# A change to a kernel

A Trainium2 kernel in Tile. Each change is traced through the code before it is run; then its result is given, and at the end why.

## The inputs

From the reference program:

~~~python
D_MODEL = 2048
BATCH = 1
SEQ = 256
DEPTH = 2
LRU_WIDTH = D_MODEL // 2
LRU_HEADS = 4
LRU_BLOCK = LRU_WIDTH // LRU_HEADS
CONV_WIDTH = 4
LRU_C = 8.0
HGRN_WIDTH = D_MODEL // 2
HGRN_EXPAND = 128
HGRN_HEADS = HGRN_WIDTH // HGRN_EXPAND
HGRN_HEAD_V = HGRN_WIDTH // HGRN_HEADS
HGRN_CHUNK = 64
ATTN_HEADS = 16
HEAD_DIM = D_MODEL // ATTN_HEADS
ROPE_DIM = HEAD_DIM // 4
ROPE_THETA = 500000.0
DILATED_GROUPS = ((128, 1), (512, 4), (2048, 16))
DSWA_BLOCK = 128
D_FF = 4 * D_MODEL
NORM_EPS = 1e-6
N_EVEN = (DEPTH + 1) // 2
N_ODD = DEPTH // 2
IN_SPLITS = (LRU_WIDTH, 2 * LRU_WIDTH, 2 * LRU_WIDTH + HGRN_WIDTH,
             2 * LRU_WIDTH + 2 * HGRN_WIDTH, 2 * LRU_WIDTH + 3 * HGRN_WIDTH)
IN_COLS = 2 * LRU_WIDTH + 4 * HGRN_WIDTH
kernel_name = 'hybrid_rglru_hgrn2_dilated_swa'
F32 = jnp.float32
~~~

The reference program's inputs, by name, type and shape:

~~~text
x: float32 [1, 256, 2048]
positions: int32 [1, 256]
norm_mix: float32 [2, 2048]
norm_mlp: float32 [2, 2048]
final_norm: float32 [2048]
rec_w_in: float32 [1, 2048, 6144]
rec_conv_w: float32 [1, 4, 1024]
rec_conv_b: float32 [1, 1024]
lru_w_a: float32 [1, 4, 256, 256]
lru_b_a: float32 [1, 1024]
lru_w_i: float32 [1, 4, 256, 256]
lru_b_i: float32 [1, 1024]
lru_lambda: float32 [1, 1024]
hgrn_lb_logits: float32 [3, 1024]
hgrn_g_norm: float32 [1, 1024]
rec_w_out: float32 [1, 2048, 2048]
attn_w_qkv: float32 [1, 2048, 6144]
attn_w_o: float32 [1, 2048, 2048]
mlp_w1: float32 [2, 2048, 8192]
mlp_w2: float32 [2, 8192, 2048]
~~~

## The kernel

This version passes the check below. Parts that the changes do not touch are left out, as marked.

~~~python
import math
from contextlib import ExitStack
import numpy as np
import concourse.bass as bass
import concourse.tile as tile
from concourse import mybir
from concourse._compat import with_exitstack
F32 = mybir.dt.float32
F32R = mybir.dt.float32r
BF16 = mybir.dt.bfloat16
I32 = mybir.dt.int32
I8 = mybir.dt.int8
AF = mybir.ActivationFunctionType
OP = mybir.AluOpType
AX = mybir.AxisListType
PSUM = bass.MemoryType.PSUM
P = 128
S = 256
D = 2048
KB = D // P
EPS = 1e-6
LEVELS = (1, 2, 4, 8, 16)
NLEV = len(LEVELS)
COLS = {}
# ... lines 25 to 30 left out
NCOL = _at
TC_ID, TC_LNC, TC_FREQ, TC_SIGN = 0, 128, 512, 513
NTAB = 514
@with_exitstack
def trunk_kernel(ctx, tc, x, xtok, cols, tab, masks, pos, fin, w_in, w_gate, w_out, w_qkv, w_o, w1, w2, out):
    nc = tc.nc
    pool = lambda name, bufs=1, **kw: ctx.enter_context(tc.tile_pool(name=name, bufs=bufs, **kw))
    cst = pool("cst")
    act = pool("act")
    wraw = pool("wraw", 3)
    whi = pool("whi", 3)
    wlo = pool("wlo", 3)
    tmp = pool("tmp", 2)
    mixers = ExitStack()
    pmm = pool("pmm", 3, space=PSUM)
    psc = pool("psc", 1, space=PSUM)
    stream = lambda: tc.high_priority(offset=PRIO)
    urgent = lambda: tc.high_priority(offset=URGENT)
    V, A, T = nc.vector, nc.scalar, nc.tensor
    xall = act.tile([P, KB * S], F32, name="xall")
    xin = xall.rearrange("p (k s) -> p k s", s=S)
    xres = xall.rearrange("p (j d) -> p j d", j=2)
    bufa = act.tile([P, KB, 2 * S], F32R, name="bufa")
    bufb = act.tile([P, KB, 2 * S], F32R, name="bufb")
    units = []
    made = {}
    order_of = lambda src: ORDERS[0 if src is w1 else 2 if src is w_o else 1]
    def plan2(src, i):
        for what, u in order_of(src):
            units.append((src, None if u is None else i + u, what, i))
    where = {"x": (w_in, lambda i: i, 1), "y": (w_in, lambda i: 8 + i, 1), "g": (w_gate, lambda i: i, 1),
             "v": (w_in, lambda i: 16 + 16 * i, 4), "h": (w_in, lambda i: 20 + i // 4 * 16 + i % 4 * 3, 3)}
    for step in ORDER.split():
        src, first, n = where[step[0]]
        units.extend((src, first(int(step[1])) + i) for i in range(n))
    units.extend((w_out, 4 * n + g) for n in range(4) for g in (2, 3, 0, 1))
    for layer in range(2):
        if layer:
            for v, heads in ((0, 24), (32, 8)):
                plan2(w_qkv, v)
                units.extend((w_qkv, v + 8 + i) for i in range(heads))
            plan2(w_o, 0)
            units.extend((w_o, 8 + i) for i in range(8))
        for q in range(4):
            for src in (w1, w2):
                for n in range(0, 4, 2):
                    plan2(src, layer * 64 + q * 16 + 4 * n)
    at = [0, 0]
    class Weights:
        def __init__(self, raw, step=2048):
            self.raw = raw
            self.hi = whi.tile([P, 2048], F32R, name="hi")
            self.lo = wlo.tile([P, 2048], F32R, name="lo")
            for at in range(0, 2048, step) if step else ():
                self.split(at, step)
        def split(self, at, n):
            h, l = self.part(at, n)
            w = self.raw[:, at:at + n]
            A.copy(h, w)
            V.tensor_tensor(l, w, h.bitcast(F32), OP.subtract)
        def part(self, at, n):
            return self.hi[:, at:at + n], self.lo[:, at:at + n]
    def fetch():
# ... lines 94 to 96 left out
        at[0] += 1
        src, i = units[u][:2]
        with stream():
            if len(units[u]) > 2:
                combine(u, *units[u])
                return
            r = wraw.tile([P, 2048], F32, name="raw")
            nc.sync.dma_start(r, src[i])
            made[u] = Weights(r, 1024)
    held = {}
    def combine(u, src, i, what, i0):
        def load(name, j, home=wraw):
            held[name] = home.tile([P, 2048], F32, name="raw" if home is wraw else name)
            nc.sync.dma_start(held[name], src[j])
        def add(to, x, y):
            V.tensor_tensor(held[to], held[x], held[y], OP.add)
        if what == "a":
            load("t1", i0 + 4, both)
            load("a", i)
            held["s"] = both.tile([P, 2048], F32, name="s")
            add("s", "a", "t1")
        elif what in ("n", "d"):
            load(what, i)
        ahead = units[u + 1][2:3] if u + 1 < len(units) else ()
        if ahead == ("t2",):
            load("c", i0 + 5)
            nc.gpsimd.dma_start(held["t1"], src[i0 + 5], accum_op=OP.add)
            add("s", "s", "c")
        made[u] = Weights(held[{"t1": "s", "t2": "s", "t3": "t1", "t4": "s"}.get(what, what)])
        if what == "c":
            nc.gpsimd.dma_start(held["s"], src[i0 + 1], accum_op=OP.add)
    def fetch_first():
        for u in range(4):
            at[0] += 1
            r = wraw.tile([P, 2048], F32, name="raw")
            src, i = units[u]
            n = (4, 2, 1, 1)[u]
            for m in range(n):
                ks = slice(4 * u + m * 4 // n, 4 * u + (m + 1) * 4 // n)
                ws = slice(m * 2048 // n, (m + 1) * 2048 // n)
                nc.sync.dma_start(xin[:, ks], x[:, ks])
                nc.sync.dma_start(r[:, ws], src[i][:, ws])
                if m == 0 and n > 1:
                    made[u] = Weights(r, 0)
                for k in range(ks.start, ks.stop):
                    split_to(bufa[:, k], xin[:, k], col("nmix0", k))
                if n > 1:
                    made[u].split(m * 2048 // n, 2048 // n)
                else:
                    made[u] = Weights(r, 1024)
    def unit(src, i):
        u = at[1]
        assert units[u][0] is src and units[u][1] in (None, i), (u, i)
        at[1] += 1
        if u + 2 >= at[0]:
            fetch()
        return made.pop(u)
    chain = []
    def mm(*args, **kw):
        chain[:] = [after(T.matmul(*args, **kw), chain)]
    def turn(out_, in_):
        chain[:] = [after(T.transpose(out_, in_, ident), chain)]
    later, turns = [], []
    def flush(due=None):
        todo = later[:due]
        del later[:due]
        for f in todo:
            f()
    def turn_some(age=2):
        for t in turns:
            t[0] += 1
        for _ in range(2):
            if turns and turns[0][0] >= age:
                turns.pop(0)[1]()
    def after(ins, names):
        ins = getattr(ins, "ins", ins)
        for n in names:
            tc.add_manual_dep(ins, n, NOSYNC, reason="order on one engine")
        return ins.name
    tables = {AF.Exp: 0, AF.Tanh: 0, AF.Sigmoid: 1, AF.Sqrt: 2, AF.Sin: 3}
    luts = {"kind": None, "now": [], "before": []}
    spare = cst.tile([P, 1], F32, name="spare")
    def lut(out_, in_, func, **kw):
        i = A.activation(out_, in_, func, **kw)
        if luts["kind"] != tables[func]:
            luts.update(kind=tables[func], before=luts["now"], now=[])
        luts["now"].append(after(i, luts["now"][:1] or luts["before"]))
    def cross(p, w, jobs, parts="hl"):
        for part in parts:
            for blk, mov, first, last in jobs:
                h, l = w.part(blk * P, P)
                if part == "h":
                    mm(p, h, mov, start=first, stop=False, skip_group_check=True)
                else:
                    mm(p[:, S:], l, mov[:, :S], start=False, stop=last, skip_group_check=True)
    def direct(p, w, jobs):
        p = p[:, :S]
        for blk, mov, first, last in jobs:
            h, l = w.part(blk * P, P)
            mm(p, h, mov[:, :S], start=first, stop=False)
            mm(p, h, mov[:, S:], start=False, stop=False)
            mm(p, l, mov[:, :S], start=False, stop=last)
    HA, XA, YA = direct, direct, direct
    def split_to(dst, src, gain=None):
        if gain is None:
            h, l = dst[..., :S], dst[..., S:]
            A.copy(h, src)
            V.tensor_tensor(l, src, h.bitcast(F32), OP.subtract)
        else:
            A.activation(dst[:, :S], src, AF.Copy, scale=gain)
            V.scalar_tensor_tensor(dst[:, S:], src, gain, dst[:, :S].bitcast(F32),
                                   op0=OP.mult, op1=OP.subtract)
    c_ = cst.tile([P, NCOL], F32, name="c_")
    col = lambda n, i=0, w=1: c_[:, COLS[n][0] + i:COLS[n][0] + i + w]
    ones = cst.tile([P, P], F32, name="ones")
    V.memset(ones, 1.0)
    lut(spare, ones[:, :1], AF.Exp)
    warm = psc.tile([P, P], F32, name="po", bufs=1)
    for _ in range(WARM):
        T.matmul(warm, ones, ones, start=True, stop=True)
    with tc.high_priority():
        nc.scalar.dma_start(c_, cols)
        fetch_first()
    tab_ = cst.tile([P, NTAB], F32, name="tab_")
    nc.sync.dma_start(tab_, tab)
    msk = cst.tile([P, NLEV, P], I8, name="msk")
    nc.sync.dma_start(msk, masks)
    ident = tab_[:, TC_ID:TC_ID + P]
    lnc = tab_[:, TC_LNC:TC_LNC + 384]
    epsc = cst.tile([P, 1], F32, name="epsc")
    V.memset(epsc, EPS)
    one = ones[:, :1]
    class FirstNorm:
        def __init__(self):
            self.ss, self.n = [], 0
        def add(self, blk):
            self.n += 1
            q = wk.tile([P, S], F32, name="t1", bufs=2)
            A.activation(q, blk, AF.Square)
            if self.n == 1:
                self.ss.append(wk.tile([P, S], F32, name="q", bufs=1))
                V.tensor_copy(self.ss[0], q)
            elif self.n < KB:
                V.tensor_tensor(self.ss[0], self.ss[0], q, OP.add)
            else:
                self.ss.append(q)
        def mean(self):
            p = psc.tile([P, 512], F32, name="pt", bufs=1)
            for j in range(2):
                for i, q in enumerate(self.ss):
                    T.matmul(p[:, 2 * j:2 * j + 1], q[:, j * P:j * P + P], one, start=i == 0, stop=i == 1)
            m = tmp.tile([P, 2], F32, name="nm2", bufs=2)
            V.tensor_scalar(m, p[:, 0:4:2], 1.0 / D, EPS, op0=OP.mult, op1=OP.add)
            return m
    class Norm:
        def __init__(self):
            self.ss = tmp.tile([P, 2, 4], F32, name="ss", bufs=2)
        def add(self, j, n):
            q = tmp.tile([P, S], F32, name="z").bitcast(BF16)
            A.activation(q, xres[:, j, n * 512:n * 512 + 512], AF.Square, accum_out=self.ss[:, j, n:n + 1])
        def mean(self):
            m = tmp.tile([P, 2], F32, name="nm2", bufs=2)
            V.tensor_reduce(m, self.ss, AX.X, OP.add)
            V.tensor_scalar(m, m, 1.0 / D, EPS, op0=OP.mult, op1=OP.add)
            return m
        def inv_mean(self):
            m = self.mean()
            V.reciprocal(m, m)
            return m
    def over_tokens(r, turn=lambda o, i: T.transpose(o, i, ident)):
        p = psc.tile([P, 512], F32, name="pt", bufs=1)
        for j in range(2):
            turn(p[:, j * P:j * P + P], r[:, j:j + 1].to_broadcast([P, P]))
        return p[:, :S]
    def rstd(nrm):
        r = tmp.tile([P, 2], F32, name="nr2", bufs=2)
        rsqrt(r, nrm.mean(), 2)
        return r
    def rsqrt(r, v, n):
        t = tmp.tile([P, n], F32, name=f"rs{n}", bufs=2)
        V.tensor_scalar(t.bitcast(I32), v.bitcast(I32), 1, None, op0=OP.logical_shift_right)
        V.tensor_scalar(r.bitcast(I32), t.bitcast(I32), -1.0, float(0x5F3759DF), op0=OP.mult, op1=OP.add)
        for _ in range(3):
            V.tensor_tensor(t, r, r, OP.mult)
            V.scalar_tensor_tensor(t, t, -0.5, v, op0=OP.mult, op1=OP.mult)
            V.scalar_tensor_tensor(r, t, 1.5, r, op0=OP.add, op1=OP.mult)
    def tokens(src, i0, mov, kgs=(0, 1, 2, 3), by_k=False):
        ks = PAIRED if src is w_o else range(KB)
        ps = [pmm.tile([P, 512], F32, name="p") for _ in range(2)]
        for g in kgs:
# ... lines 287 to 289 left out
            for j, i in order:
# ... lines 291 to 293 left out
                xl = mov[:, k, S + j * P:S + j * P + P]
                first, last = g == kgs[0] and i == 0, g == kgs[-1] and i == 3
                mm(ps[j], xh, h, start=first, stop=False)
                mm(ps[j], xh, l, start=False, stop=False)
# ... lines 298 to 300 left out
    def tokens_group(src, i0, rt=None, by_k=False, kgs=(0, 1, 2, 3)):
        ps = tokens(src, i0, bufa, kgs, by_k)
        v = vgs.tile([P, 2, 512], F32, name="vg")
        with urgent():
            for j in range(2):
                A.activation(v[:, j], ps[j], AF.Copy, scale=1.0 if rt is None else rt[:, j:j + 1])
        return v
    def project(src, i, mov, acc=None):
        w = unit(src, i)
        p = pmm.tile([P, 512], F32, name="p")
        jobs = [(k, mov[:, k], k == 0, k == KB - 1) for k in range(KB)]
        (acc or cross)(p, w, jobs)
        return p
    vgs = mixers.enter_context(tc.tile_pool(name="vgs", bufs=1))
    wk = mixers.enter_context(tc.tile_pool(name="wk", bufs=2))
# ... lines 316 to 319 left out
    rs = tmp.tile([P, S], F32, name="nr", bufs=1)
    A.copy(rs, over_tokens(rt))
    nc.sync.dma_start(xres, xtok)
    sp = cst.tile([P, 8], F32, name="sp")
    lam = col("lam", 0, 8)
    e1 = cst.tile([P, 8], F32, name="e1")
    e2 = cst.tile([P, 8], F32, name="e2")
    e3 = cst.tile([P, 8], F32, name="e3")
# ... lines 328 to 340 left out
    sp8 = cst.tile([P, 8], F32, name="sp8")
    V.tensor_scalar(sp8, sp, -8.0, None, op0=OP.mult)
    sp4 = cst.tile([P, 8], F32, name="sp4")
    V.tensor_scalar(sp4, sp, -4.0, None, op0=OP.mult)
    lb = cst.tile([P, 8], F32, name="lb")
    omlb = cst.tile([P, 8], F32, name="omlb")
    ex = cst.tile([P, 24], F32, name="ex")
# ... lines 348 to 358 left out
    def scaled(p, z, acc=None):
        with urgent():
            if acc is direct:
                V.tensor_tensor(z, p[:, :S], rs, OP.mult)
            else:
                t = wk.tile([P, S], F32, name="t1", bufs=2)
                A.copy(t, p[:, S:])
                V.tensor_tensor(z, p[:, :S], t, OP.add)
                V.tensor_tensor(z, z, rs, OP.mult)
    def normed(p, name, bufs=2, acc=None):
        z = wk.tile([P, S], F32, name=name, bufs=bufs)
        scaled(p, z, acc)
        return z
    def halves(t, c, second):
        return t.rearrange("p (n two c) -> p n two c", two=2, c=c)[:, :, int(second), :]
    def hgrn_v(i):
        v = tokens_group(w_in, 16 + i * 16, rt if i else None, by_k=not i)
        if not i:
            for j in range(2):
                A.activation(v[:, j], v[:, j], AF.Copy, scale=rt[:, j:j + 1])
        return v
    def hgrn(hd, vg):
        u0 = 16 + (hd // 4) * 16 + 4 + (hd % 4) * 3
        oml = omlb[:, hd:hd + 1]
        qk = wk.tile([P, 2 * S], F32, name="qk", bufs=3)
# ... lines 384 to 390 left out
        f = wk.tile([P, S], F32, name="f", bufs=3)
# ... lines 392 to 394 left out
        pd = psc.tile([P, 2, P], F32, name="pd", bufs=1)
# ... lines 396 to 398 left out
        st = wk.tile([P, 3, P], F32, name="st", bufs=3)
# ... lines 400 to 404 left out
        while c <= 128:
            pl = psc.tile([P, 2, 64], F32, name="pl", bufs=2)
            if c == 128:
                plf = pl.rearrange("p j c -> p (j c)")
                T.matmul(plf, kq[:, :P], qp[:, P:], start=True, stop=True)
                A.copy(st[:, 2], plf)
                break
            for j in range(2):
                js = slice(j * P, j * P + P)
                T.matmul(pl[:, j], kq[:, js], halves(qp[:, js], c, True), start=True, stop=True)
            if c <= 16:
                lv = LEVELS.index(c)
                V.copy_predicated(halves(stf, c, True), msk[:, lv].rearrange("p (n c) -> p n c", c=c),
                                  pl.rearrange("p j (n c) -> p (j n) c", c=c))
            elif c == 32:
                for n in range(2):
                    ps_ = slice(64 * n, 64 * n + 32)
                    A.copy(st[ps_, :2, 64 * n + 32:64 * n + 64], pl[ps_, :, 32 * n:32 * n + 32])
            else:
                A.copy(st[:64, :2, 64:], pl[:64])
            n = S // (2 * c)
            tt = tot.rearrange("p (n two) -> p n two", two=2)
# ... lines 427 to 431 left out
            nt = wk.tile([P, n], F32, name=f"tot{n}", bufs=2)
            V.tensor_tensor(nt, tt[:, :, 0], tt[:, :, 1], OP.mult)
            tot = nt
            c *= 2
        vs = slice((hd % 4) * P, (hd % 4) * P + P)
        po = psc.tile([P, 2, P], F32, name="po", bufs=1)
        T.matmul(po[:, 0], st[:, 0], vg[:, 0, vs], start=True, stop=True)
        T.matmul(po[:, 1], st[:, 2], vg[:, 0, vs], start=True, stop=False)
        T.matmul(po[:, 1], st[:, 1], vg[:, 1, vs], start=False, stop=True)
        o = wk.tile([P, 2, P], F32, name="ho", bufs=2)
        hs = wk.tile([P, 2], F32, name="hs", bufs=2)
        for j in range(2):
            A.activation(o[:, j], po[:, j], AF.Square, accum_out=hs[:, j:j + 1])
        V.tensor_scalar(hs, hs, 1.0 / P, EPS, op0=OP.mult, op1=OP.add)
        hr = wk.tile([P, 2], F32, name="hr", bufs=2)
        rsqrt(hr, hs, 2)
        for j in range(2):
            A.activation(o[:, j], po[:, j], AF.Copy, scale=hr[:, j:j + 1])
        pt = psc.tile([P, 2, P], F32, name="pt", bufs=1)
        for j in range(2):
            T.transpose(pt[:, j], o[:, j], ident)
        p = project(w_in, u0 + 2, bufa, HA)
        z = normed(p, "hz", 4, HA)
        g = wk.tile([P, S], F32, name="g", bufs=2)
        lut(g, z, AF.Sigmoid)
        V.scalar_tensor_tensor(g, z, col("gn", hd), g, op0=OP.mult, op1=OP.mult)
        V.tensor_tensor(g, pt.rearrange("p j c -> p (j c)"), g, OP.mult)
        split_to(bufb[:, 8 + hd], g)
    xc = wk.tile([P, 8, S], F32, name="xc", bufs=1)
    def lru_in(b):
        p = project(w_in, b, bufa, XA)
        xp = wk.tile([P, S + 4], F32, name="xp", bufs=1)
        V.memset(xp[:, :4], 0.0)
        scaled(p, xp[:, 4:], XA)
        A.activation(xc[:, b], xp[:, 4:], AF.Identity, bias=col("conv_b", b), scale=col("conv_w", 24 + b))
        for i in range(3):
            V.scalar_tensor_tensor(xc[:, b], xp[:, 1 + i:1 + i + S], col("conv_w", 8 * i + b), xc[:, b],
                                   op0=OP.mult, op1=OP.add)
        split_to(bufb[:, b], xc[:, b])
    def lru_gates(gp):
        w = unit(w_gate, gp)
        gr = wk.tile([P, 4, S], F32, name="gr", bufs=1)
        gi = wk.tile([P, 4, S], F32, name="gi", bufs=1)
        for m in range(4):
            b = 4 * gp + m
            for gate, (g, bname) in enumerate(((gr, "b_a"), (gi, "b_i"))):
                p = pmm.tile([P, 512], F32, name="p")
                direct(p, w, [(gate * 8 + 2 * m + k, bufb[:, (b // 2) * 2 + k], k == 0, k == 1)
                              for k in range(2)])
                with urgent():
                    lut(g[:, m], p[:, :S], AF.Sigmoid, bias=col(bname, b))
        for m in range(4):
# ... lines 484 to 494 left out
    def lru_out(b):
        p = project(w_in, 8 + b, bufa, YA)
        y = tmp.tile([P, S], F32, name="z")
        scaled(p, y, YA)
        q = wk.tile([P, S], F32, name="q", bufs=1)
        A.activation(q, y, AF.Square, scale=math.sqrt(0.044715))
        V.scalar_tensor_tensor(q, q, 1.0, y, op0=OP.add, op1=OP.mult)
        lut(q, q, AF.Sigmoid, scale=2.0 * math.sqrt(2.0 / math.pi))
        V.tensor_tensor(y, y, q, OP.mult)
        V.tensor_tensor(y, y, xc[:, b], OP.mult)
        split_to(bufb[:, b], y)
    vgroups = {}
    for step in ORDER.split():
        i = int(step[1])
        if step[0] == "v":
            vgroups[i] = hgrn_v(i)
        elif step[0] == "h":
            hgrn(i, vgroups[i // 4])
        else:
            {"x": lru_in, "y": lru_out, "g": lru_gates}[step[0]](i)
    mixers.close()
    pairs = ExitStack()
    def open_pairs(layer):
        pool_ = pairs.enter_context(tc.tile_pool(name=f"pair{layer}", bufs=1))
        return pool_, pool_.tile([P, 4, 2, 512], F32R, name="formh")
    def part_forms(f, k, m, at, src):
        hi, lo = (f[:, k:k + m, h].rearrange("p m (f c) -> p m f c", f=4)[:, :, at] for h in range(2))
        A.copy(hi, src)
        V.tensor_tensor(lo, src, hi.bitcast(F32), OP.subtract)
    def combos(s1, s2, s3, s4, a11, a21, a12, a22):
        V.tensor_tensor(s1, a21, a22, OP.subtract)
        V.tensor_tensor(s3, a11, a21, OP.subtract)
        V.tensor_tensor(s2, s1, a11, OP.subtract)
        V.tensor_tensor(s4, a12, s2, OP.add)
    both = ctx.enter_context(tc.tile_pool(name="both", bufs=1))
    formx = both.tile([P, 4, 2, 512], F32R, name="formx")
    pair, formh = open_pairs(0)
    def add_res(ps, n, nrm, scale=None):
        at = slice(n * 512, n * 512 + 512)
        with urgent():
            for j in range(2):
                V.scalar_tensor_tensor(xres[:, j, at], ps[j], 1.0 if scale is None else scale[:, j:j + 1],
                                       xres[:, j, at], op0=OP.mult, op1=OP.add)
                if nrm:
                    nrm.add(j, n)
    def to_features(n, gname, forms=None):
        def work(half):
            k = 4 * n + 2 * half
            with urgent():
                p = psc.tile([P, 2, S], F32, name="pl", bufs=2)
                for j in range(2):
                    for i in range(2):
                        turn(p[:, i, j * P:j * P + P], xres[:, j, (k + i) * P:(k + i) * P + P])
                if forms is None:
                    for i in range(2):
                        split_to(bufa[:, k + i], p[:, i], col(gname, k + i))
                    return
                z = pair.tile([P, 2, 2, P], F32, name="y4" if half else "y21")
                for i in range(2):
                    A.activation(z[:, i], p[:, i].rearrange("p (j c) -> p j c", j=2), AF.Copy, scale=col(gname, k + i))
                split_to(bufa[:, k:k + 2], z.rearrange("p i j c -> p i (j c)"))
                a11, a21, a12, a22 = (z[:, i, j] for i in range(2) for j in range(2))
                combos(a22, a11, a21, a12, a11, a21, a12, a22)
                part_forms(forms, k // 2, 1, slice(0, 4), z.rearrange("p i j (one c) -> p one (i j) c", one=1))
        turns.extend([-half if forms else 0, lambda half=half: work(half)] for half in range(2))
    def out_project(src, gname, kgs, ns=range(4), nrm=None):
        nrm = nrm or Norm()
        for n in ns:
            add_res(tokens(src, 4 * n, bufb, kgs), n, nrm)
            to_features(n, gname, formx if n < 2 else None)
        return nrm
    nrm = out_project(w_out, "nmlp0", (2, 3, 0, 1))
    def blocks(src, i0, n0, mov, forms, events, final):
        plain = lambda j, k: (mov[:, k, j * P:j * P + P], mov[:, k, S + j * P:S + j * P + P])
        form = lambda f, k: (forms[:, k, 0, f * P:f * P + P], forms[:, k, 1, f * P:f * P + P])
        side = {"a": lambda i: plain(0, 2 * i), "d": lambda i: plain(0, 2 * i + 1), "t4": lambda i: plain(1, 2 * i + 1),
                "t1": lambda i: form(3, i), "t2": lambda i: form(0, i), "t3": lambda i: form(1, i),
                "c": lambda i: form(2, i)}
        alpha, delta, gamma = (pmm.tile([P, 512], F32, name="p") for _ in range(3))
        beta = psc.tile([P, 512], F32, name="pt" if src is w_qkv and i0 else "po" if n0 else "pd", bufs=1)
        bank = {"a": beta, "t1": psc.tile([P, 512], F32, name="po", bufs=1) if src is w_o else alpha, "t2": beta, "c": alpha, "t3": beta, "d": gamma, "t4": beta}
        sums = {(0, 0): gamma, (0, 1): beta, (1, 0): alpha, (1, 1): delta}
        opened = []
        def times(bank, w, get):
            for i in range(4):
                h, l = w.part(i * 512, 512)
                xh, xl = get(i)
                mm(bank, xh, h, start=not any(b is bank for b in opened), stop=False, skip_group_check=True)
                opened.append(bank)
                mm(bank, xh, l, start=False, stop=False, skip_group_check=True)
                mm(bank, xl, h, start=False, stop=i == 3, skip_group_check=True)
        plains, done = [0, 0], []
        for what, u in order_of(src):
            w = unit(src, None if u is None else i0 + 4 * n0 + u)
            due = len(later)
            done.append(what)
            if what != "n":
                times(bank[what], w, side[what])
                if what in events:
                    events[what](bank[what])
                elif what == "c" and plains[1] == 2:
                    final(1, 0, alpha)
            else:
                n, g = divmod(u, 4)
                plains[n] += 1
                for j in (1, 0) if n else (0, 1):
                    times(sums[n, j], w, lambda i, j=j, g=g: plain(j, 4 * g + i))
                    if plains[n] == 2 and (n, j, "c" in done) != (1, 0, False):
                        final(n, j, sums[n, j])
                flush(due)
            turn_some()
    def to_h(n, tiles):
        def work():
            ps = []
            for y in tiles:
                ps.append(psc.tile([P, 4, P], F32, name="pl", bufs=2))
                for i in range(4):
                    turn(ps[-1][:, i], y[:, i * P:i * P + P])
            with urgent():
                for j, p in enumerate(ps):
                    h = bufb[:, 4 * n:4 * n + 4, j * P:j * P + P]
                    A.copy(h, p)
                    V.tensor_tensor(bufb[:, 4 * n:4 * n + 4, S + j * P:S + j * P + P], p, h.bitcast(F32), OP.subtract)
                if n < 2:
# ... lines 619 to 624 left out
                    for v, at in ((z, slice(1, 4, 2)), (t, slice(0, 4, 2))):
                        part_forms(formh, 2 * n, 2, at, v.rearrange("p (m two) c -> p m two c", two=2))
        later.append(work)
    def first(i0, n0):
        keep, tiles = {}, {}
        def hold(name, copy, bufs=1):
            def event(bank):
                with urgent():
                    keep[name] = pair.tile([P, 512], F32, name=name, bufs=bufs)
                    copy(keep[name], bank)
            return event
        def relu2(n, j, y, src):
            A.activation(y, src, AF.Relu)
            A.activation(y, y, AF.Square)
            tiles[n, j] = y
            if (n, 1 - j) in tiles:
                to_h(n0 + n, (tiles[n, 0], tiles[n, 1]))
        def u3(bank):
            with urgent():
                y = keep["y4"]
                V.tensor_tensor(y, y, bank, OP.subtract)
                V.tensor_tensor(y, keep["delta"], y, OP.add)
                relu2(1, 1, y, y)
        def final(n, j, bank):
            with urgent():
                if (n, j) == (1, 1):
                    keep["delta"] = bank
                elif (n, j) == (0, 1):
                    y = pair.tile([P, 512], F32, name="y21")
                    relu2(0, 1, y, bank)
                else:
                    y = keep["y2" if n else "y1"]
                    V.tensor_tensor(y, bank, y, OP.subtract if n else OP.add)
                    relu2(n, j, y, y)
        blocks(w1, i0, n0, bufa, formx, {"a": hold("y1", A.copy, 2), "t1": hold("y4", V.tensor_copy), "t2": hold("y2", A.copy),
                                             "t3": u3}, final)
    def second(i0, n0, nrm, r2, r2n, done, gains=None, src=w2, forms=None):
        def to_x(bank, j, n, r, last):
            at = slice(n * 512, n * 512 + 512)
            with urgent():
                V.scalar_tensor_tensor(xres[:, j, at], bank, r if isinstance(r, float) else r[:, j:j + 1],
                                       xres[:, j, at], op0=OP.mult, op1=OP.add)
                if nrm and last:
                    nrm.add(j, n)
        def e5(bank):
            to_x(bank, 1, n0 + 1, r2, False)
            if src is w_o:
                to_x(bank, 0, n0 + 1, r2, False)
        def u2(bank):
            to_x(bank, 0, n0 + 1, r2n, False)
            if gains:
                gains()
        def u3(bank):
            to_x(bank, 1, n0 + 1, r2n, True)
            done(n0 + 1)
        blocks(src, i0, n0, bufb, forms or formh,
               {"a": lambda b: to_x(b, 0, n0, r2, False), "t1": e5, "t2": u2, "t3": u3},
               lambda n, j, b: to_x(b, j, n0 + n, r2, (n, j) != (1, 1)))
        done(n0)
    def mlp(layer, nrm, nxt, gname):
        fing = []
        def gains():
            for n, name in enumerate(("y1", "y1", "y2", "y4")):
                fing.append(pair.tile([P, 512], F32, name=name, bufs=2 if n < 2 else 1))
                nc.gpsimd.dma_start(fing[n], bass.AP(tensor=fin.tensor, offset=fin.offset + 512 * n,
                                                     ap=[[0, P], [1, 512]]))
        r2 = nrm.inv_mean()
        r2n = tmp.tile([P, 2], F32, name="r2n", bufs=2)
        V.tensor_scalar(r2n, r2, -1.0, None, op0=OP.mult)
        if not gname:
            lut(spare, epsc, AF.Sqrt)
        for q in range(4):
            ends = nxt if q == 3 else None
            def done(n):
                if ends is None:
                    return
                if gname:
                    to_features(n, gname, formx if n < 2 else None)
                elif n != LAST:
                    def gain(n=n, at=slice(n * 512, n * 512 + 512)):
                        for j in range(2):
                            V.tensor_tensor(xres[:, j, at], xres[:, j, at], fing[n], OP.mult)
                    if n < 2:
                        turns.append([-3, gain])
                    else:
                        with urgent():
                            gain()
            for n in (0, 2):
                first(layer * 64 + q * 16, n)
            for n in (0, 2):
                second(layer * 64 + q * 16, n, ends, r2, r2n, done, gains if ends and not gname and not n else None)
        return fing
    nx1 = Norm()
    mlp(0, nrm, nx1, "nmix1")
    pairs.close()
    vgs = mixers.enter_context(tc.tile_pool(name="vgs1", bufs=1))
    wk = mixers.enter_context(tc.tile_pool(name="wk2", bufs=2))
    angles = {}
    swap = [(i + 16) % 32 for i in range(32)]
    def rotary():
        ppi = wk.tile([32, S], I32, name="ra", bufs=2)
        nc.gpsimd.dma_start(ppi, bass.AP(tensor=pos.tensor, offset=pos.offset, ap=[[0, 32], [1, S]]))
        ang = wk.tile([32, S], F32, name="rb", bufs=2)
        cosT = wk.tile([32, S], F32, name="cosT", bufs=1)
        sinT = wk.tile([32, S], F32, name="sinT", bufs=1)
        after(V.tensor_copy(ang, ppi), lastv)
        V.tensor_scalar(ang, ang, tab_[:32, TC_FREQ:TC_FREQ + 1], None, op0=OP.mult)
        MAGIC = 12582912.0
        V.tensor_scalar(cosT, ang, 1.0 / (2.0 * math.pi), None, op0=OP.mult)
        V.tensor_scalar(cosT, cosT, MAGIC, None, op0=OP.add)
        V.tensor_scalar(cosT, cosT, MAGIC, None, op0=OP.subtract)
        rest = 2.0 * math.pi
        for bits in (5, 13, 21, None):
            part = rest if bits is None else math.floor(rest * 2.0 ** bits) / 2.0 ** bits
            rest -= part
            V.scalar_tensor_tensor(ang, cosT, -part, ang, op0=OP.mult, op1=OP.add)
        PI = float(np.nextafter(np.float32(math.pi), np.float32(0)))
        V.tensor_scalar(cosT, ang, math.pi / 2, None, op0=OP.add)
        V.tensor_scalar(sinT, cosT, math.pi, -2.0 * math.pi, op0=OP.is_gt, op1=OP.mult)
        V.tensor_tensor(cosT, cosT, sinT, OP.add)
        V.tensor_scalar(cosT, cosT, PI, -PI, op0=OP.min, op1=OP.max)
        V.tensor_scalar(sinT, ang, PI, -PI, op0=OP.min, op1=OP.max)
        lut(cosT, cosT, AF.Sin)
        lut(sinT, sinT, AF.Sin)
        V.tensor_scalar(sinT, sinT, tab_[:32, TC_SIGN:TC_SIGN + 1], None, op0=OP.mult)
        angles.update(cos=cosT, sin=sinT)
    def rope(t):
        a = wk.tile([32, S], F32, name="ra", bufs=2)
        b = wk.tile([32, S], F32, name="rb", bufs=2)
        V.stream_shuffle(a, t[:32], swap)
        V.tensor_tensor(b, t[:32], angles["cos"], OP.mult)
        V.tensor_tensor(a, a, angles["sin"], OP.mult)
        V.tensor_tensor(t[:32], a, b, OP.add)
    def scores(u0):
        p = project(w_qkv, u0, bufa)
        q = normed(p, "hz", 3)
        rope(q)
        p = project(w_qkv, u0 + 1, bufa)
        k = normed(p, "hz", 3)
        rope(k)
        ps_ = psc.tile([P, 384], F32, name="pl", bufs=2)
        T.matmul(ps_[:, :P], q[:, :P], k[:, :P], start=True, stop=True)
        T.matmul(ps_[:, P:], q[:, P:], k, start=True, stop=True)
        s = wk.tile([P, 384], F32, name="as", bufs=2)
        V.scalar_tensor_tensor(s, ps_, P ** -0.5, lnc, op0=OP.mult, op1=OP.add)
        nm = wk.tile([P, 2], F32, name="nm", bufs=2)
        ll = wk.tile([P, 2], F32, name="ll", bufs=2)
        for j, sl in enumerate((slice(0, P), slice(P, 384))):
            V.tensor_reduce(nm[:, j:j + 1], s[:, sl], AX.X, OP.max, negate=True)
            lut(s[:, sl], s[:, sl], AF.Exp, bias=nm[:, j:j + 1], accum_out=ll[:, j:j + 1])
        V.reciprocal(ll, ll)
        for j, sl in enumerate((slice(0, P), slice(P, 384))):
            V.tensor_scalar(s[:, sl], s[:, sl], ll[:, j:j + 1], None, op0=OP.mult)
        pt = psc.tile([P, 384], F32, name="pd", bufs=1)
        for j in range(3):
            T.transpose(pt[:, j * P:j * P + P], s[:, j * P:j * P + P], ident)
        st = wk.tile([P, 384], F32, name="pT", bufs=4)
        A.copy(st, pt)
        return st
    def mix(hd, st, vg, bank="po", bufs=1):
        vs = slice((hd % 8) * P, (hd % 8) * P + P)
        po = psc.tile([P, S], F32, name=bank, bufs=bufs)
        T.matmul(po, vg[:, 0, vs], st[:, :S], start=True, stop=False, skip_group_check=True)
        T.matmul(po[:, P:], vg[:, 1, vs], st[:, S:], start=False, stop=True, skip_group_check=True)
        split_to(bufb[:, hd], po)
    with urgent():
        rt = rstd(nx1)
    lastv = []
    def values(i0):
        v = vgs.tile([P, 2, 2, 512], F32, name="vg")
        def hold(n, j, copy):
            def event(bank):
                with urgent():
                    copy(v[:, j, n], bank)
            return event
        def add(n, j, *args, scale=True):
            with urgent():
                lastv[:] = [after(V.tensor_tensor(v[:, j, n], *args), [])]
                if scale:
                    A.activation(v[:, j, n], v[:, j, n], AF.Copy, scale=rt[:, j:j + 1])
        def final(n, j, bank):
            if (n, j) == (0, 1):
                with urgent():
                    A.activation(v[:, j, n], bank, AF.Copy, scale=rt[:, j:j + 1])
            elif (n, j) == (1, 0):
                add(n, j, bank, v[:, j, n], OP.subtract)
            else:
                add(n, j, bank, v[:, j, n], OP.add, scale=not n)
        def u3(bank):
            add(1, 1, v[:, 1, 1], bank, OP.subtract)
        blocks(w_qkv, i0, 0, bufa, formx,
               {"a": hold(0, 0, A.copy), "t1": hold(1, 1, V.tensor_copy), "t2": hold(1, 0, A.copy), "t3": u3}, final)
        return v.rearrange("p j n c -> p j (n c)")
    vg = values(0)
    rs = tmp.tile([P, S], F32, name="nr", bufs=1)
    with urgent():
        A.copy(rs, over_tokens(rt, turn))
    rotary()
    for hd in range(8):
        mix(hd, scores(8 + 2 * hd), vg)
    pend = [scores(24 + 2 * i) for i in range(4)]
    vg = values(32)
    for i, bank in enumerate((("po", 1), ("pd", 1), ("pl", 2), ("pl", 2))):
        mix(8 + i, pend[i], vg, *bank)
    z = both.tile([P, 2048], F32, name="s").rearrange("p (m i j c) -> p m i j c", m=4, i=2, j=2)
    def mixed_forms(m):
        zm, b = z[:, m], bufb[:, 2 * m:2 * m + 2].bitcast(F32)
        V.tensor_tensor(zm.rearrange("p i j c -> p i (j c)"), b[..., :S], b[..., S:], OP.add)
        a11, a21, a12, a22 = (zm[:, i, j] for i in range(2) for j in range(2))
        combos(a22, a11, a21, a12, a11, a21, a12, a22)
        part_forms(formx, m, 1, slice(0, 4), zm.rearrange("p i j (one c) -> p one (i j) c", one=1))
    for i in range(4):
        mix(12 + i, scores(40 + 2 * i), vg)
        mixed_forms(i)
    mixers.close()
    pair, formh = open_pairs(1)
    nrm = Norm()
    second(0, 0, nrm, 1.0, -1.0, lambda n: to_features(n, "nmlp1", formx), src=w_o, forms=formx)
    out_project(w_o, "nmlp1", (0, 1, 2, 3), (2, 3), nrm)
    fnorm = Norm()
    fing = mlp(1, nrm, fnorm, None)
    done = [n for n in range(4) if n != LAST]
    roots, sums2, rr = [], [], []
    with urgent():
        for j in range(2):
            m = tmp.tile([P, 1], F32, name="fm", bufs=2)
            r = tmp.tile([P, 1], F32, name="fr", bufs=2)
            t = tmp.tile([P, 1], F32, name="ft", bufs=2)
            ss = fnorm.ss[:, j]
            V.tensor_tensor(m, ss[:, done[0]:done[0] + 1], ss[:, done[1]:done[1] + 1], OP.add)
            V.tensor_tensor(m, m, ss[:, done[2]:done[2] + 1], OP.add)
            V.tensor_scalar(m, m, 1.0 / D, EPS, op0=OP.mult, op1=OP.add)
            i = V.scalar_tensor_tensor(m, ss[:, LAST:LAST + 1], 1.0 / D, m, op0=OP.mult, op1=OP.add)
            sums2.append(getattr(i, "ins", i).name)
            i = A.activation(t, m, AF.Sqrt)
            roots.append(getattr(i, "ins", i).name)
            V.reciprocal(r, t)
            V.tensor_tensor(t, r, r, OP.mult)
            V.scalar_tensor_tensor(t, t, -0.5, m, op0=OP.mult, op1=OP.mult)
            V.scalar_tensor_tensor(r, t, 1.5, r, op0=OP.add, op1=OP.mult)
            rr.append(r)
        for j in range(2):
            for n, e in ((0, A), (LAST, V), (1, A if j else V), (3, V if j else A)):
                at = slice(n * 512, n * 512 + 512)
                x_ = xres[:, j, at]
                if n == LAST:
                    V.scalar_tensor_tensor(x_, x_, rr[j], fing[n], op0=OP.mult, op1=OP.mult)
                elif e is A:
                    i = A.activation(x_, x_, AF.Copy, scale=rr[j])
                    if n == 3:
# ... lines 875 to 879 left out
            for h in range(2):
                at = slice(h * 1024, h * 1024 + 1024)
                (nc.scalar if j and not h else nc.sync).dma_start(out[:, j, at], xres[:, j, at])
    pairs.close()
LAST = 2
PRIO = 150
URGENT = 400
ORDER = "v0 h0 x0 h1 x1 h2 x2 h3 x3 v1 h4 x4 h5 x5 h6 x6 h7 x7 g0 y0 y1 y2 y3 g1 y4 y5 y6 y7"
WARM = 12
LINE = 64
SCRATCH = 4096
_A = (("a", 0), ("t1", 4))
_B = (("t2", 5), ("c", None))
_C = (("t3", None), ("d", 1), ("n", 2), ("t4", None), ("n", 3))
ORDERS = (_A + (("n", 6),) + _B + (("n", 7),) + _C, _A + (("n", 7),) + _B + (("n", 6),) + _C,
          (("n", 6),) + _A + (("n", 7),) + _B + _C)
NOSYNC = mybir.DependencyInfo(mybir.DependencyClass.NoSync, mybir.DependencyReason.DATA)
def _tables():
    ident = np.eye(P, dtype=np.float32)
    q = np.arange(S)[:, None]
    k = np.arange(S)[None, :]
    d = q - k
    c = ((d >= 0) & (d <= 128)).astype(np.int32) + ((d >= 0) & (d % 4 == 0)) + ((d >= 0) & (d % 16 == 0))
    lnc = np.where(c > 0, np.log(np.maximum(c, 1)), -1e30).astype(np.float32)
    half = 16
    e = np.arange(half, dtype=np.float32) * np.float32(2.0 / 32)
    freq = (np.float32(1.0) / np.power(np.float32(500000.0), e, dtype=np.float32)).astype(np.float32)
    tab = np.zeros((P, NTAB), np.float32)
    tab[:, :P] = ident
    tab[:, TC_LNC:TC_LNC + P] = lnc[:P, :P]
    tab[:, TC_LNC + P:TC_LNC + 384] = lnc[P:]
    tab[:32, TC_FREQ] = np.tile(freq, 2)
    tab[:32, TC_SIGN] = np.repeat(np.array([-1.0, 1.0], np.float32), half)
    masks = np.zeros((P, NLEV, P), np.int8)
    s = np.arange(P)[:, None]
    for lv, c_ in enumerate(LEVELS):
        col = np.arange(64)[None, :]
        m = (s // (2 * c_) == col // c_) & (s % (2 * c_) < c_)
        masks[:, lv, :64] = m
        masks[:, lv, 64:] = m
    return tab, masks
PAIRED = (0, 2, 4, 6, 1, 3, 5, 7) + tuple(range(8, KB))
def _layout(a):
    n = np.asarray
    blk = lambda w, nb=P: n(w).reshape(w.shape[0] // P, P, w.shape[1] // nb, nb)
    def feat(w):
        return blk(w).transpose(2, 1, 0, 3).reshape(w.shape[1] // P, P, -1)
    def toks(w, order=range(KB)):
        b = n(w).reshape(KB, P, -1)[list(order)].reshape(4, 4, P, w.shape[1] // 512, 512)
        return b.transpose(3, 0, 2, 1, 4).reshape(-1, P, 2048)
    colv = lambda v: n(v).reshape(-1, P).T
    cols = [colv(a["norm_mix"][0]), colv(a["norm_mix"][1]), colv(a["norm_mlp"][0]), colv(a["norm_mlp"][1]),
            colv(a["rec_conv_w"][0]), colv(a["rec_conv_b"][0]), colv(a["lru_b_a"][0]),
# ... lines 933 to 939 left out
    for g in range(2):
        w_in.append(fv[4 * g:4 * g + 4])
        for h in range(4 * g, 4 * g + 4):
            w_in += [fq[h:h + 1], fq[8 + h:9 + h], fg[h:h + 1]]
    def gate(w):
        return n(w).reshape(2, 2, 2, P, 2, P).transpose(0, 3, 1, 4, 2, 5).reshape(2, P, 8, P)
# ... lines 946 to 949 left out
    w_qkv = [v_[:8], *qk[:24], v_[8:], *qk[24:]]
    w1 = np.concatenate([toks(n(w)[:, q * 2048:q * 2048 + 2048], PAIRED) for w in a["mlp_w1"] for q in range(4)])
    w2 = np.concatenate([toks(n(w)[q * 2048:q * 2048 + 2048], PAIRED) for w in a["mlp_w2"] for q in range(4)])
    tab, masks = _tables()
    c = np.ascontiguousarray
    return {
# ... lines 956 to 961 left out
        "w_in": c(np.concatenate(w_in)), "w_gate": c(w_gate), "w_out": c(toks(n(a["rec_w_out"][0]))),
        "w_qkv": c(np.concatenate(w_qkv)), "w_o": c(toks(n(a["attn_w_o"][0]), PAIRED)),
        "w1": w1, "w2": w2,
    }
def kernel(**inputs):
    import concourse.bacc as bacc
    from concourse.bass_utils import run_bass_kernel_spmd
    inputs = {k: np.asarray(v) for k, v in inputs.items()}
    nc = bacc.Bacc("TRN2", target_bir_lowering=False, num_devices=1, dynamic_dma_scratch_size=SCRATCH)
    arrays, args = {}, []
    for name, a in _layout(inputs).items():
        arrays[f"in_{name}"] = a
        args.append(nc.dram_tensor(f"in_{name}", a.shape, mybir.dt.from_np(a.dtype), kind="ExternalInput").ap())
    args.append(nc.dram_tensor("out_0", (P, 2, D), F32, kind="ExternalOutput").ap())
    with tile.TileContext(nc, schedule_with_timeline_sim=True) as tc:
        trunk_kernel(tc, *args)
    r = run_bass_kernel_spmd(nc, [arrays], core_ids=[0])
# ... lines 979 to 981 left out
~~~

## The check

Each version is built for the chip and then run in the instruction-level simulator with its race detector on. The run must end, and the outputs must be finite and agree with the reference within bounds. A version can fail by a data race, a semaphore race, a deadlock, NaN or inf, wrong values, a read of memory that it has not written, or a refusal by the build. The simulator fills memory that was never written with NaN and refuses most reads of bytes that still belong to an earlier tile. Tile gives a tile its slot at its first write; tiles of one tag take their slots in the order in which the code first writes them, while other ready work may be reordered; a deadlock over slots is found when the kernel is built. The race detector takes semaphore waits and drains, with what follows from them, as order. Queue order serves between TensorE's matmuls and transposes, except in the row-tile case below; on another engine it does not order a compute instruction's write after an earlier compute instruction's read, whatever the distance. It also counts as data races, when nothing orders them, two engines on one PSUM bank and 32-partition quadrant, reads included; two matmuls from different row tiles of one tiling mode into one bank and quadrant; and two Pool instructions in which different Q7 cores both read or both write the same 16 partitions, the cores being counted from each operand's start partition. A wait on an engine's compute instruction covers its earlier compute instructions. Most reads of SBUF or PSUM bytes last written under another tensor's name are refused, padding included.

## Change 1, to the kernel above

~~~diff
--- before.py
+++ after.py
@@ -54,7 +54,7 @@
     bufb = act.tile([P, KB, 2 * S], F32R, name="bufb")
     units = []
     made = {}
-    order_of = lambda src: ORDERS[0 if src is w1 else 2 if src is w_o else 1]
+    order_of = lambda src: ORDERS[0 if src in (w1, w_o) else 1]
     def plan2(src, i):
         for what, u in order_of(src):
             units.append((src, None if u is None else i + u, what, i))
@@ -103,7 +103,7 @@
             r = wraw.tile([P, 2048], F32, name="raw")
             nc.sync.dma_start(r, src[i])
             made[u] = Weights(r, 1024)
-    held = {}
+    held, waiting = {}, []
     def combine(u, src, i, what, i0):
         def load(name, j, home=wraw):
             held[name] = home.tile([P, 2048], F32, name="raw" if home is wraw else name)
@@ -117,12 +117,19 @@
             add("s", "a", "t1")
         elif what in ("n", "d"):
             load(what, i)
+        def make(step=2048):
+            made[u] = Weights(held[{"t1": "s", "t2": "s", "t3": "t1", "t4": "s"}.get(what, what)], step)
         ahead = units[u + 1][2:3] if u + 1 < len(units) else ()
         if ahead == ("t2",):
             load("c", i0 + 5)
             nc.gpsimd.dma_start(held["t1"], src[i0 + 5], accum_op=OP.add)
+            if src is not w1:
+                make()
             add("s", "s", "c")
-        made[u] = Weights(held[{"t1": "s", "t2": "s", "t3": "t1", "t4": "s"}.get(what, what)])
+        if src is w1 or ahead != ("t2",):
+            make(2048 if src is w1 or what != "t2" else 0)
+        if src is not w1 and what == "t2":
+            waiting.append(made[u])
         if what == "c":
             nc.gpsimd.dma_start(held["s"], src[i0 + 1], accum_op=OP.add)
     def fetch_first():
@@ -572,7 +579,7 @@
                 "c": lambda i: form(2, i)}
         alpha, delta, gamma = (pmm.tile([P, 512], F32, name="p") for _ in range(3))
         beta = psc.tile([P, 512], F32, name="pt" if src is w_qkv and i0 else "po" if n0 else "pd", bufs=1)
-        bank = {"a": beta, "t1": psc.tile([P, 512], F32, name="po", bufs=1) if src is w_o else alpha, "t2": beta, "c": alpha, "t3": beta, "d": gamma, "t4": beta}
+        bank = {"a": beta, "t1": alpha, "t2": beta, "c": alpha, "t3": beta, "d": gamma, "t4": beta}
         sums = {(0, 0): gamma, (0, 1): beta, (1, 0): alpha, (1, 1): delta}
         opened = []
         def times(bank, w, get):
@@ -583,23 +590,23 @@
                 opened.append(bank)
                 mm(bank, xh, l, start=False, stop=False, skip_group_check=True)
                 mm(bank, xl, h, start=False, stop=i == 3, skip_group_check=True)
-        plains, done = [0, 0], []
+        plains = [0, 0]
         for what, u in order_of(src):
             w = unit(src, None if u is None else i0 + 4 * n0 + u)
             due = len(later)
-            done.append(what)
             if what != "n":
                 times(bank[what], w, side[what])
                 if what in events:
                     events[what](bank[what])
-                elif what == "c" and plains[1] == 2:
-                    final(1, 0, alpha)
+                if what == "t1" and waiting:
+                    with stream():
+                        waiting.pop().split(0, 2048)
             else:
                 n, g = divmod(u, 4)
                 plains[n] += 1
                 for j in (1, 0) if n else (0, 1):
                     times(sums[n, j], w, lambda i, j=j, g=g: plain(j, 4 * g + i))
-                    if plains[n] == 2 and (n, j, "c" in done) != (1, 0, False):
+                    if plains[n] == 2:
                         final(n, j, sums[n, j])
                 flush(due)
             turn_some()
@@ -666,10 +673,6 @@
                                        xres[:, j, at], op0=OP.mult, op1=OP.add)
                 if nrm and last:
                     nrm.add(j, n)
-        def e5(bank):
-            to_x(bank, 1, n0 + 1, r2, False)
-            if src is w_o:
-                to_x(bank, 0, n0 + 1, r2, False)
         def u2(bank):
             to_x(bank, 0, n0 + 1, r2n, False)
             if gains:
@@ -678,7 +681,8 @@
             to_x(bank, 1, n0 + 1, r2n, True)
             done(n0 + 1)
         blocks(src, i0, n0, bufb, forms or formh,
-               {"a": lambda b: to_x(b, 0, n0, r2, False), "t1": e5, "t2": u2, "t3": u3},
+               {"a": lambda b: to_x(b, 0, n0, r2, False), "t1": lambda b: to_x(b, 1, n0 + 1, r2, False),
+                "t2": u2, "t3": u3},
                lambda n, j, b: to_x(b, j, n0 + n, r2, (n, j) != (1, 1)))
         done(n0)
     def mlp(layer, nrm, nxt, gname):
@@ -775,17 +779,19 @@
         V.reciprocal(ll, ll)
         for j, sl in enumerate((slice(0, P), slice(P, 384))):
             V.tensor_scalar(s[:, sl], s[:, sl], ll[:, j:j + 1], None, op0=OP.mult)
+        return s
+    def turned(s, turn=lambda o, i: T.transpose(o, i, ident)):
         pt = psc.tile([P, 384], F32, name="pd", bufs=1)
         for j in range(3):
-            T.transpose(pt[:, j * P:j * P + P], s[:, j * P:j * P + P], ident)
+            turn(pt[:, j * P:j * P + P], s[:, j * P:j * P + P])
         st = wk.tile([P, 384], F32, name="pT", bufs=4)
         A.copy(st, pt)
         return st
-    def mix(hd, st, vg, bank="po", bufs=1):
+    def mix(hd, st, vg, bank="po", bufs=1, mm=T.matmul):
         vs = slice((hd % 8) * P, (hd % 8) * P + P)
         po = psc.tile([P, S], F32, name=bank, bufs=bufs)
-        T.matmul(po, vg[:, 0, vs], st[:, :S], start=True, stop=False, skip_group_check=True)
-        T.matmul(po[:, P:], vg[:, 1, vs], st[:, S:], start=False, stop=True, skip_group_check=True)
+        mm(po, vg[:, 0, vs], st[:, :S], start=True, stop=False, skip_group_check=True)
+        mm(po[:, P:], vg[:, 1, vs], st[:, S:], start=False, stop=True, skip_group_check=True)
         split_to(bufb[:, hd], po)
     with urgent():
         rt = rstd(nx1)
@@ -821,8 +827,8 @@
         A.copy(rs, over_tokens(rt, turn))
     rotary()
     for hd in range(8):
-        mix(hd, scores(8 + 2 * hd), vg)
-    pend = [scores(24 + 2 * i) for i in range(4)]
+        mix(hd, turned(scores(8 + 2 * hd)), vg)
+    pend = [turned(scores(24 + 2 * i)) for i in range(4)]
     vg = values(32)
     for i, bank in enumerate((("po", 1), ("pd", 1), ("pl", 2), ("pl", 2))):
         mix(8 + i, pend[i], vg, *bank)
@@ -833,11 +839,18 @@
         a11, a21, a12, a22 = (zm[:, i, j] for i in range(2) for j in range(2))
         combos(a22, a11, a21, a12, a11, a21, a12, a22)
         part_forms(formx, m, 1, slice(0, 4), zm.rearrange("p i j (one c) -> p one (i j) c", one=1))
-    for i in range(4):
-        mix(12 + i, scores(40 + 2 * i), vg)
+    for i in range(3):
+        mix(12 + i, turned(scores(40 + 2 * i)), vg)
         mixed_forms(i)
-    mixers.close()
-    pair, formh = open_pairs(1)
+        if i == 2:
+            mixed_forms(3)
+    last = scores(46)
+    def last_mix(st):
+        nonlocal pair, formh
+        mix(15, st, vg, mm=mm)
+        mixers.close()
+        pair, formh = open_pairs(1)
+    turns.append([0, lambda: turns.insert(0, [0, lambda st=turned(last, turn): last_mix(st)])])
     nrm = Norm()
     second(0, 0, nrm, 1.0, -1.0, lambda n: to_features(n, "nmlp1", formx), src=w_o, forms=formx)
     out_project(w_o, "nmlp1", (0, 1, 2, 3), (2, 3), nrm)
@@ -891,8 +904,7 @@
 _A = (("a", 0), ("t1", 4))
 _B = (("t2", 5), ("c", None))
 _C = (("t3", None), ("d", 1), ("n", 2), ("t4", None), ("n", 3))
-ORDERS = (_A + (("n", 6),) + _B + (("n", 7),) + _C, _A + (("n", 7),) + _B + (("n", 6),) + _C,
-          (("n", 6),) + _A + (("n", 7),) + _B + _C)
+ORDERS = (_A + (("n", 6),) + _B + (("n", 7),) + _C, _A + (("n", 7),) + _B + (("n", 6),) + _C)
 NOSYNC = mybir.DependencyInfo(mybir.DependencyClass.NoSync, mybir.DependencyReason.DATA)
 def _tables():
     ident = np.eye(P, dtype=np.float32)
~~~

### Trace

1. Hunks in order.
- `order_of`: w_o now takes ORDERS[0], as w1 does.
- `held, waiting`: a new Python list.
- `combine`: gains `make(step)`; outside w1 the unit before t2 is split before `add("s","s","c")`, and t2 gets `Weights(...,0)`, which goes into `waiting`. Tags hi, lo, s.
- `blocks` bank map: t1 always uses alpha; the extra "po" tile for w_o is gone.
- `blocks` loop: `done` and the "c" final are removed; after t1 the waiting split of 2048 columns runs.
- `second`: `e5` becomes one `to_x` lambda.
- `scores` returns `s`; `turned` does the transposes into `psc` tag "pd", bufs=1; `mix` takes an `mm`.
- Heads 0 to 11 are wrapped in `turned`.
- Head 15's transposes, mix, `mixers.close()` and `open_pairs(1)` move into `turns`; `mixed_forms(3)` moves earlier.
- ORDERS loses its third entry.

2. New w_o order: a0, t1, n6, t2, c, n7, t3, d, n2, t4, n3. Does the fetch plan agree? `plan2(w_o, 0)` and `blocks` both call `order_of(src)`, so `unit`'s assertion sees the same sequence. The remaining w_o units 8 to 15 are untouched. Agreement holds.

3. Is t2's hi/lo written before it is read? `fetch_first` leaves at[0]=4; the test `u + 2 >= at[0]` then makes `unit(u)` fetch u+2. With a at index 0, `unit(t1)` (index 1) fetches index 3, t2, so `waiting` holds it before `times(bank["t1"],...)`. After those matmuls, `waiting.pop().split(0, 2048)` writes both tiles. Index 3 reads them two steps later. The tile of n6, index 2, was first written earlier by `make()`, and c's comes at `unit(n6)`, after the split. First-write order is index 2, 3, 4. The lines of `fetch` that are left out could alter only the distance. Closed by the `waiting.pop()` line.

4. Does the accumulating DMA into `s` overtake the split? `if what == "c": nc.gpsimd.dma_start(held["s"], ...)` is traced at `unit(n6)`, after the split has read s. Tile sees read then write of one tile and orders them. For t1, `Weights(held["s"])` is split at t1's own combine, before the later `add("s","s","c")`. Correct contents.

5. Are the w_o sums still right with t1 in alpha? t1 opens alpha; its event adds alpha to (1,1). n6 adds to delta and alpha, c adds to alpha, n7 to delta and alpha, then `final(1,1)` and `final(1,0)` run since plains[1]==2. Block (1,0) thus gets t1 in alpha without the removed second `to_x`. The u2 event subtracts beta from (1,0), as before. w2 already sums this way, with n7 and n6 swapped. No value is lost.

6. Does `mixed_forms(3)` read an unwritten head? It reads `bufb[:, 2*m:2*m+2]`, blocks 6 and 7 for m=3, written by mixes 6 and 7 in the first loop. Moving it before head 15 is harmless. Its tile z has tag "s" in `both`; the next "s" arises at the fetch of w_o's a, made by `scores(46)`'s first `unit`, now after z's last read. Closed.

7. When does the deferred work run? The append gives age 0. `turn_some` after step a makes it 1 (assuming the list is empty; anything older would only delay it). After step t1 it is 2, so the first lambda runs: the default argument `st=turned(last, turn)` is evaluated there, and the inner entry is inserted with age 0. After n6 its age is 1, after t2 it is 2, so `last_mix` runs: mix(15), then the pool swap. Block 15 of bufb is first read by n7, `plain(j, 4*3+i)` with k=12..15, traced after c. So the data is in program order before its reader.

8. `nonlocal pair, formh`: both are locals of `trunk_kernel`. `second` gets `forms=formx`, so formh is not needed before the swap; `to_features` with formx uses `pair` only from turns queued at t3's `done(2)` or later, and n=2 passes None. Names are sound.

9. Which PSUM banks are live at the moment in step 7? In `blocks(w_o, 0, 0, ...)` the line `beta = psc.tile([P, 512], F32, name="pt" if src is w_qkv and i0 else "po" if n0 else "pd", bufs=1)` has src w_o, n0 0: the tag is "pd". `bank["a"]` is beta, so step a's matmuls are beta's first write and take the single "pd" slot. Beta is used again by t2, t3, t4 and by sums (0,1), at n2 and n3, with its last read in `final(0, 1)`.

10. `turned` asks for `psc.tile([P, 384], F32, name="pd", bufs=1)`, and its first write is the first `turn`, traced after t1, hence after beta's first write. Can the slot be had? The release of beta depends on all its accessors, including matmuls of t2, t3, t4, n2 and n3. With one slot, pt must wait for them all.

11. Can those matmuls be issued while the transposes wait? `turn` sets `chain[:] = [after(T.transpose(...), chain)]`, and `mm` does the same, so n6's first matmul depends on the third transpose, and t2's follow. These are scheduling edges on TensorE; none may be reordered before its predecessor. Cycle: transpose into pt, waiting for beta's release, waiting for the t2 to n3 matmuls, chained behind the transpose.

12. Would data alone allow it without the chain? n7 reads bufb block 15, which mix(15) writes from `st`, copied from pt; n2, t4 and n3 are chained behind n7. The cycle closes a second way. Beta's first write cannot slip behind pt either, since tiles of one tag are first written in code order and the chain puts step a before the turn.

13. Other banks: mix(15) uses "po", bufs=1, freed by the removed t1 tile, and nothing else in this w_o block takes it. Tag "pt" is idle here. Neither helps, as pt's tag in `turned` is fixed to "pd".

14. Weighing: the split, order and sum changes all close. The single-slot "pd" conflict between beta and head 15's transposes holds on every schedule and is found while Tile allocates slots, before any simulated value exists. The forecast is a deadlock reported during the build.

Verdict before the run: it deadlocks (chance of passing: 4 in 100).

### Result

The version deadlocked.

~~~text
DeadlockException: Deadlock detected!
Tile t1_12547 (needed by I-12548, InstDMACopy from kernel.py::110) is waiting for a slot of tag 't1' (without tag= or offset=, a tile's tag is its name) of pool 'both' (bufs=1); all of that tag's slots are held by t1_11862.
Tile pd_12023 (needed by I-12024, InstMatmult from kernel.py::165) is waiting for a slot of tag 'pd' (without tag= or offset=, a tile's tag is its name) of pool 'psc' (bufs=1); all of that tag's slots are held by pd_11982.
Tile hi_12060 (needed by I-12062, InstTensorCopy from kernel.py::89) is waiting for a slot of tag 'hi' (without tag= or offset=, a tile's tag is its name) of pool 'whi' (bufs=3); all of that tag's slots are held by hi_11988, hi_12006, hi_12029.
Tile raw_12191 (needed by I-12192, InstDMACopy from kernel.py::110) is waiting for a slot of tag 'raw' (without tag= or offset=, a tile's tag is its name) of pool 'wraw' (bufs=3); all of that tag's slots are held by raw_12058, raw_12104, raw_12138.
If the tiles on a line above must be live at the same time, raise bufs= for their tag or give some of them another tag.
  line 988, in kernel: with tile.TileContext(nc, schedule_with_timeline_sim=True) as tc:
~~~

## Trying a fix

Steps 9 to 11 found it: `pd_11982` is beta of the w_o block, and `pd_12023` is head 15's transpose tile, waiting at line 165, `turn`. The t1, hi and raw lines are fetches queued behind. Beta needs a bank idle throughout the block: "pt".

~~~diff
--- before.py
+++ after.py
@@ -579,5 +579,5 @@
                 "c": lambda i: form(2, i)}
         alpha, delta, gamma = (pmm.tile([P, 512], F32, name="p") for _ in range(3))
-        beta = psc.tile([P, 512], F32, name="pt" if src is w_qkv and i0 else "po" if n0 else "pd", bufs=1)
+        beta = psc.tile([P, 512], F32, name="pt" if src is w_o or src is w_qkv and i0 else "po" if n0 else "pd", bufs=1)
         bank = {"a": beta, "t1": alpha, "t2": beta, "c": alpha, "t3": beta, "d": gamma, "t4": beta}
         sums = {(0, 0): gamma, (0, 1): beta, (1, 0): alpha, (1, 1): delta}
~~~

Beta takes "pt", last used by `values(32)`, while head 15 takes "pd", freed by head 14, and mix(15) takes "po". The PSUM total stays at eight banks: three in `pmm`, five in `psc`. Block 15 is then written before n7 reads it. The remaining risk is a second fault that the deadlock hid, in the pool swap traced inside `turns` or in the late split of t2; both traced sound, so a pass is likely. Chance of passing: 87 in 100.

The patched version passed the check.

The run confirms that moving beta to "pt" removes the deadlock, and that the pool swap inside `turns` and the late split of t2 pass with it; the patched version was not run on a chip. The patch cures the fault for the check: it adds no order and keeps every part of the change. Giving the deferred transposes "pt" instead, with beta left on "pd", would break the same cycle.

## Why change 1 failed

The rule is Tile's for slots: a `bufs=1` tag has one slot, which Tile releases only after all accesses to the tile that holds it. Before the change, head 15 was turned and mixed before `second` began, so its "pd" tile was finished before beta's first write. That order of code was the protection, and deferring the transposes into `turns` removed it.

On a chip. The build stops while the instructions are being ordered, so no program exists and nothing reaches a chip.

The trace in hindsight. The forecast was right, and steps 9 to 11 decided it.

Step 8 is false in one place and inexact in another, without effect. "t3's `done(2)`": `done(n0 + 1)` with `n0` 0 is done(1). "n=2 passes None" holds for the later `out_project`, but the lambda given to this `second` passes formx for every n, and it is called only with 1 and 0. `pair` is still replaced after t2, before t3.

The result agrees with step 12 on first-write order. Step 12's second way still leans on the chain; data alone also closes the cycle, since n3 itself reads block 15 into beta. Step 13 noted that "pt" is idle in this block, and the patched version puts beta there.

The patched version keeps the split, sum and pool-swap changes of steps 3 to 8, so together they pass the check. Step 3 rested partly on left-out lines of `fetch`, step 7 on an assumed empty list.

To carry over. When work that takes a slot of a tag is deferred into the middle of another block, check whether all slots of the tag, one or more, are then held by tiles whose later uses are chained behind, or fed by, the deferred work.
